# Smaller hidden slices for the feed-forward layers, with the hidden buffer moved into scoped pools and deeper weight-side buffers

A Trainium2 kernel in Tile, reviewed for correctness before it was run.

## The reference

~~~python
import jax, jax.numpy as jnp
from jax import lax
import numpy as np
D_MODEL = 2048
BATCH = 1
SEQ = 256
DEPTH = 2
CHUNK = 64
EPS = 1e-6
N_EVEN = (DEPTH + 1) // 2
N_ODD = DEPTH // 2
GMLP_BLOCK = 128
A_HEADS = 8
A_HEAD_DIM = D_MODEL // 2 // A_HEADS
D_A = A_HEADS * A_HEAD_DIM
POOL_WINDOWS = (2, 4, 8, 16)
B_GROUPS = len(POOL_WINDOWS)
B_GROUP_DIM = D_MODEL // 2 // B_GROUPS
D_B = B_GROUPS * B_GROUP_DIM
C_HEADS = 16
Q_LORA = 512
KV_LORA = 512
NOPE_DIM = 128
ROPE_DIM = 64
V_DIM = 128
ROPE_THETA = 10000.0
Q_BLOCK = 128
D_FF = -(-8 * D_MODEL // (3 * 256)) * 256
kernel_name = "hybrid_gmlp_pool_mla_stream_trunk"
def rmsnorm(x, g):
    xf = x.astype(jnp.float32)
    y = xf * lax.rsqrt(jnp.mean(xf * xf, axis=-1, keepdims=True) + EPS)
    return (y * g.astype(jnp.float32)).astype(x.dtype)
def apply_rope(x, cos, sin):
    xf = x.astype(jnp.float32)
    half = x.shape[-1] // 2
    x1, x2 = xf[..., :half], xf[..., half:]
    return jnp.concatenate([x1 * cos - x2 * sin, x2 * cos + x1 * sin], axis=-1).astype(x.dtype)
def gmlp_mixer(uv, g_v, w_s, b_s):
    B_, S_, _ = uv.shape
    uv = jax.nn.gelu(uv)
    u, v = uv[..., :D_A], uv[..., D_A:]
    v = rmsnorm(v, g_v)
    nb = S_ // GMLP_BLOCK
    v = v.reshape(B_, nb, GMLP_BLOCK, A_HEADS, A_HEAD_DIM)
    pos_chunk = jnp.arange(GMLP_BLOCK) // CHUNK
    mask = (pos_chunk[None, :] <= pos_chunk[:, None]).astype(w_s.dtype)
    w = w_s * mask[None]
    mix = jnp.einsum('hts,bnshd->bnthd', w, v) + jnp.swapaxes(b_s, 0, 1)[None, None, :, :, None]
    return u * mix.reshape(B_, S_, D_A)
def multi_scale_pool(z, w_pool, scale):
    B_, S_, _ = z.shape
    zg = z.reshape(B_, S_, B_GROUPS, B_GROUP_DIM)
    cs = jnp.cumsum(zg.astype(jnp.float32), axis=1)
    cs = jnp.pad(cs, ((0, 0), (1, 0), (0, 0), (0, 0)))
    t1 = jnp.arange(1, S_ + 1)
    outs = []
    for g, win in enumerate(POOL_WINDOWS):
        c = cs[:, :, g]
        lo = jnp.pad(c, ((0, 0), (win - 1, 0), (0, 0)))[:, :S_]
        cnt = jnp.minimum(t1, win).astype(jnp.float32)[None, :, None]
        outs.append((c[:, 1:] - lo) / cnt)
    pooled = jnp.stack(outs, axis=2)
    d = (pooled - zg.astype(jnp.float32)).astype(z.dtype)
    y = jnp.einsum('bsgc,gcd->bsgd', d, w_pool).reshape(B_, S_, D_B)
    return y * scale
def mla(h, w_in_c, g_cq, g_ckv, w_uq, w_ukv, w_out_c, cos, sin):
    B_, S_, _ = h.shape
    p = h @ w_in_c
    c_q = p[..., :Q_LORA]
    c_kv = p[..., Q_LORA:Q_LORA + KV_LORA]
    k_rope = apply_rope(p[..., Q_LORA + KV_LORA:], cos, sin)
    q = (rmsnorm(c_q, g_cq) @ w_uq).reshape(B_, S_, C_HEADS, NOPE_DIM + ROPE_DIM)
    q_nope = q[..., :NOPE_DIM]
    q_rope = apply_rope(q[..., NOPE_DIM:], cos[:, None, :], sin[:, None, :])
    kv = (rmsnorm(c_kv, g_ckv) @ w_ukv).reshape(B_, S_, C_HEADS, NOPE_DIM + V_DIM)
    k_nope, v = kv[..., :NOPE_DIM], kv[..., NOPE_DIM:]
    nq = S_ // Q_BLOCK
    key_chunk = jnp.arange(S_) // CHUNK
    sm_scale = (NOPE_DIM + ROPE_DIM) ** -0.5
    def to_blocks(t):
        return jnp.moveaxis(t.reshape(B_, nq, Q_BLOCK, *t.shape[2:]), 1, 0)
    def attend(args):
        qn, qr, blk = args
        s = (jnp.einsum('bqhd,bkhd->bhqk', qn, k_nope)
             + jnp.einsum('bqhr,bkr->bhqk', qr, k_rope)).astype(jnp.float32) * sm_scale
        q_chunk = (blk * Q_BLOCK + jnp.arange(Q_BLOCK)) // CHUNK
        mask = key_chunk[None, :] <= q_chunk[:, None]
        s = jnp.where(mask[None, None], s, -jnp.inf)
        pr = jax.nn.softmax(s, axis=-1).astype(v.dtype)
        return jnp.einsum('bhqk,bkhd->bqhd', pr, v)
    o = lax.map(attend, (to_blocks(q_nope), to_blocks(q_rope), jnp.arange(nq)))
    o = jnp.moveaxis(o, 0, 1).reshape(B_, S_, C_HEADS * V_DIM)
    return o @ w_out_c
def swiglu(h, w_gate, w_up, w_down):
    return (jax.nn.silu(h @ w_gate) * (h @ w_up)) @ w_down
def setup_inputs(seed: int = 0) -> dict:
    key = jax.random.key(seed)
    ks = jax.random.split(key, 24)
    f32 = jnp.float32
    def w(k, shape, fan_in):
        return jax.random.normal(k, shape, f32) * (fan_in ** -0.5)
    def gain(k, shape):
        return 1.0 + 0.05 * jax.random.normal(k, shape, f32)
    return {
        'x': jax.random.normal(ks[0], (BATCH, SEQ, D_MODEL), f32),
        'g_mix': gain(ks[1], (DEPTH, D_MODEL)),
        'g_ffn': gain(ks[2], (DEPTH, D_MODEL)),
        'g_final': gain(ks[3], (D_MODEL,)),
        'w_in_ab': w(ks[4], (N_EVEN, D_MODEL, 2 * D_A + D_B), D_MODEL),
        'g_v': gain(ks[5], (N_EVEN, D_A)),
        'w_s': w(ks[6], (N_EVEN, A_HEADS, GMLP_BLOCK, GMLP_BLOCK), GMLP_BLOCK),
        'b_s': 1.0 + 0.1 * jax.random.normal(ks[7], (N_EVEN, A_HEADS, GMLP_BLOCK), f32),
        'w_pool': w(ks[8], (N_EVEN, B_GROUPS, B_GROUP_DIM, B_GROUP_DIM), B_GROUP_DIM),
        'pool_scale': 1.0 + 0.1 * jax.random.normal(ks[9], (N_EVEN, D_B), f32),
        'w_out_ab': w(ks[10], (N_EVEN, D_A + D_B, D_MODEL), D_A + D_B),
        'w_in_c': w(ks[11], (N_ODD, D_MODEL, Q_LORA + KV_LORA + ROPE_DIM), D_MODEL),
        'g_cq': gain(ks[12], (N_ODD, Q_LORA)),
        'g_ckv': gain(ks[13], (N_ODD, KV_LORA)),
        'w_uq': w(ks[14], (N_ODD, Q_LORA, C_HEADS * (NOPE_DIM + ROPE_DIM)), Q_LORA),
        'w_ukv': w(ks[15], (N_ODD, KV_LORA, C_HEADS * (NOPE_DIM + V_DIM)), KV_LORA),
        'w_out_c': w(ks[16], (N_ODD, C_HEADS * V_DIM, D_MODEL), C_HEADS * V_DIM),
        'w_gate': w(ks[17], (DEPTH, D_MODEL, D_FF), D_MODEL),
        'w_up': w(ks[18], (DEPTH, D_MODEL, D_FF), D_MODEL),
        'w_down': w(ks[19], (DEPTH, D_FF, D_MODEL), D_FF),
    }
def reference(x, g_mix, g_ffn, g_final, w_in_ab, g_v, w_s, b_s, w_pool, pool_scale, w_out_ab,
              w_in_c, g_cq, g_ckv, w_uq, w_ukv, w_out_c, w_gate, w_up, w_down):
    S_ = x.shape[1]
    pos = jnp.arange(S_, dtype=jnp.float32)
    inv_freq = ROPE_THETA ** (-jnp.arange(0, ROPE_DIM, 2, dtype=jnp.float32) / ROPE_DIM)
    ang = pos[:, None] * inv_freq[None, :]
    cos, sin = jnp.cos(ang), jnp.sin(ang)
    for layer in range(DEPTH):
        i = layer // 2
        h = rmsnorm(x, g_mix[layer])
        if layer % 2 == 0:
            p = h @ w_in_ab[i]
            a = gmlp_mixer(p[..., :2 * D_A], g_v[i], w_s[i], b_s[i])
            b = multi_scale_pool(p[..., 2 * D_A:], w_pool[i], pool_scale[i])
            mix = jnp.concatenate([a, b], axis=-1) @ w_out_ab[i]
        else:
            mix = mla(h, w_in_c[i], g_cq[i], g_ckv[i], w_uq[i], w_ukv[i], w_out_c[i], cos, sin)
        x = x + mix
        x = x + swiglu(rmsnorm(x, g_ffn[layer]), w_gate[layer], w_up[layer], w_down[layer])
    return rmsnorm(x, g_final)
_drawn_inputs = setup_inputs
def setup_inputs(seed=0):
    import zlib
    import numpy as np
    out = dict(_drawn_inputs(seed))
    spreads = {}
    factors = {'g_v': 3.106, 'g_cq': 8.0, 'g_ckv': 6.845}
    for name, (base, spread) in spreads.items():
        noise = np.random.default_rng([zlib.crc32(name.encode()), seed]).standard_normal(out[name].shape)
        drawn = base * np.exp(spread * noise) if base else spread * noise
        out[name] = __import__('jax').numpy.asarray(drawn.astype(out[name].dtype))
    for name, factor in factors.items():
        out[name] = (out[name] * factor).astype(out[name].dtype)
    return out
~~~

## The kernel before

This version passed the check below.

~~~python
from contextlib import ExitStack
import concourse.bass as bass
import concourse.tile as tile
from concourse import mybir
from concourse._compat import with_exitstack
from concourse.masks import make_identity
F32 = mybir.dt.float32
F32R = mybir.dt.float32r
AF = mybir.ActivationFunctionType
ALU = mybir.AluOpType
AX = mybir.AxisListType
P = 128
D = 2048
T = 256
KD = D // P
DFF = 5632
NF = DFF // P
PARTS = (4, 4, 3)
SEVEN = (2, 4, 6, 7)
EIGHT = tuple(j for j in range(KD // 2) if j not in SEVEN)
AHEAD = 2
EPS = 1e-6
NH = 16
SM = (128 + 64) ** -0.5
WIN = (2, 4, 8, 16)
SPLIT = 1024
@with_exitstack
def trunk(ctx: ExitStack, tc: tile.TileContext, a: dict, out: bass.AP):
    nc = tc.nc
    pool = lambda name, bufs, **kw: ctx.enter_context(tc.tile_pool(name=name, bufs=bufs, **kw))
    const = pool("const", 1)
    big = pool("big", 1)
    raws = pool("raws", 3)
    whs = pool("whs", 6)
    wls = pool("wls", 6)
    evs = pool("evs", 7)
    stat = pool("stat", 2)
    ps_mm = pool("ps_mm", 4, space=bass.MemoryType.PSUM)
    ps_sm = pool("ps_sm", 4, space=bass.MemoryType.PSUM)
    def stage(**bufs):
        st = ExitStack()
        return st, *(st.enter_context(tc.tile_pool(name=n, bufs=b)) for n, b in bufs.items())
    def ev(shape, dtype=F32):
        return evs.tile([P, *shape], dtype, name="ev")
    x = big.tile([P, 2, D], F32, name="x")
    xs = big.tile([P, KD, 2 * T], F32R, name="xs")
    pending = []
    gains = const.tile([P, a["gains"].shape[1]], F32, name="gains")
    nc.scalar.dma_start(out=gains, in_=a["gains"])
    cnt = const.tile([P, 16], F32, name="cnt")
    g_at = {}
    at = 0
    for name, n in GAINS:
        g_at[name] = at
        at += n
    def gain(name, i):
        return gains[:, g_at[name] + i:g_at[name] + i + 1]
    ones = const.tile([P, P], F32, name="ones")
    nc.vector.memset(ones, 1.0)
    ident = const.tile([P, P], F32, name="ident")
    make_identity(nc, ident)
    mhalf = const.tile([P, 2], F32, name="mhalf")
    nc.vector.memset(mhalf, -0.5)
    half = const.tile([P, 2], F32, name="half")
    nc.vector.memset(half, 0.5)
    warm = const.tile([P, 1], F32, name="warm")
    nc.scalar.activation(out=warm, in_=ones[:, 0:1], func=AF.Gelu_apprx_tanh)
    ps = ps_sm.tile([P, 512], F32, name="sm")
    for _ in range(10):
        nc.tensor.matmul(ps[:, :P], lhsT=ones, rhs=ones, start=True, stop=True)
    def split_weights(src, n):
        raw = raws.tile([P, 2 * SPLIT], F32, name="raw")
        nc.sync.dma_start(out=raw[:, :n], in_=src)
        return split_raw(raw, n)
    def split_raw(raw, n, step=SPLIT):
        parts = []
        for o in range(0, n, step):
            m = min(step, n - o)
            wh = whs.tile([P, SPLIT], F32R, name="wh")
            wl = wls.tile([P, SPLIT], F32R, name="wl")
            nc.scalar.activation(out=wh[:, :m], in_=raw[:, o:o + m], func=AF.Copy)
            nc.vector.tensor_tensor(out=wl[:, :m], in0=raw[:, o:o + m], in1=wh[:, :m].bitcast(F32), op=ALU.subtract)
            parts.append((wh, wl, m))
        return parts
    def column(w, nk, moving):
        ps = ps_mm.tile([P, 2 * T], F32, name="mm")
        k = 0
        for o in range(0, nk * P, 2 * SPLIT):
            n = min(2 * SPLIT, nk * P - o)
            for wh, wl, m in split_weights(w[:, o:o + n], n):
                for j in range(m // P):
                    product(ps, wh[:, j * P:(j + 1) * P], wl[:, j * P:(j + 1) * P], moving[:, k, :], k == 0, k == nk - 1)
                    k += 1
                    if k % 4 == 0:
                        next_pending()
        return ps
    def next_pending(n=1):
        for _ in range(min(n, len(pending))):
            pending.pop(0)()
    def product(ps, wh, wl, mv, first, last):
        if last and not first:
            nc.tensor.matmul(ps[:, :T], lhsT=wl, rhs=mv[:, :T], start=False, stop=False)
            nc.tensor.matmul(ps, lhsT=wh, rhs=mv, start=False, stop=True)
        else:
            nc.tensor.matmul(ps, lhsT=wh, rhs=mv, start=first, stop=False)
            nc.tensor.matmul(ps[:, :T], lhsT=wl, rhs=mv[:, :T], start=False, stop=last)
    def short_product(ps, wh, wl, mv, first, last):
        nc.tensor.matmul(ps[:, :T], lhsT=wh, rhs=mv[:, :T], start=first, stop=False)
        nc.tensor.matmul(ps[:, :T], lhsT=wh, rhs=mv[:, T:], start=False, stop=False)
        nc.tensor.matmul(ps[:, :T], lhsT=wl, rhs=mv[:, :T], start=False, stop=last)
    def columns(w, nk, nm, moving):
        per = (2 * SPLIT) // (nk * P)
        for m0 in range(0, nm, per):
            n = min(per, nm - m0)
            parts = split_weights(w[:, m0 * nk * P:(m0 + n) * nk * P], n * nk * P)
            for i in range(n):
                ps = ps_mm.tile([P, 2 * T], F32, name="mm")
                for k in range(nk):
                    o = (i * nk + k) * P
                    wh, wl, _ = parts[o // SPLIT]
                    s = slice(o % SPLIT, o % SPLIT + P)
                    short_product(ps, wh[:, s], wl[:, s], moving[:, k, :], k == 0, k == nk - 1)
                yield m0 + i, ps[:, :T]
    def gather_halves(ps):
        c = ev([T])
        nc.scalar.activation(out=c, in_=ps[:, T:], func=AF.Copy)
        s = ev([T])
        nc.vector.tensor_tensor(out=s, in0=ps[:, :T], in1=c, op=ALU.add)
        return s
    def split_into(dst, src, scale=None):
        if scale is None:
            nc.scalar.activation(out=dst[:, :T], in_=src, func=AF.Copy)
            nc.vector.tensor_tensor(out=dst[:, T:], in0=src, in1=dst[:, :T].bitcast(F32), op=ALU.subtract)
        else:
            nc.scalar.activation(out=dst[:, :T], in_=src, func=AF.Copy, scale=scale)
            nc.vector.scalar_tensor_tensor(out=dst[:, T:], in0=src, scalar=scale, in1=dst[:, :T].bitcast(F32),
                                           op0=ALU.mult, op1=ALU.subtract)
    def add_square(acc, src, first):
        if first:
            nc.scalar.activation(out=acc, in_=src, func=AF.Square)
        else:
            sq = ev([T])
            nc.scalar.activation(out=sq, in_=src, func=AF.Square)
            nc.vector.tensor_tensor(out=acc, in0=acc, in1=sq, op=ALU.add)
    def rstd_of(accs, n):
        ps = ps_sm.tile([P, 512], F32, name="sm")
        for t in range(2):
            for i, acc in enumerate(accs):
                nc.tensor.matmul(ps[:, t:t + 1], lhsT=acc[:, t * P:(t + 1) * P], rhs=ones[:, 0:1], start=i == 0, stop=i == len(accs) - 1)
        v = stat.tile([P, 2], F32, name="rstd_v")
        nc.vector.tensor_scalar(out=v, in0=ps[:, :2], scalar1=1.0 / n, scalar2=EPS, op0=ALU.mult, op1=ALU.add)
        tok = stat.tile([P, 2], F32, name="rtok")
        nc.gpsimd.tensor_tensor(out=tok, in0=v, in1=mhalf, op=ALU.pow)
        return tok
    def spread(tok):
        ps = ps_sm.tile([P, 512], F32, name="sm")
        for t in range(2):
            nc.tensor.matmul(ps[:, t * P:(t + 1) * P], lhsT=tok[:, t:t + 1].broadcast_to([P, P]), rhs=ident, start=True, stop=True)
        return ps[:, :T]
    def kept(ps, scale=1.0):
        r = qpool.tile([P, T], F32, name="rstd")
        nc.scalar.activation(out=r, in_=ps, func=AF.Copy, scale=scale)
        return r
    def token_product(ps, hi, lo, wh, wl, first, last):
        nc.tensor.matmul(ps, lhsT=hi, rhs=wh, start=first, stop=False)
        nc.tensor.matmul(ps, lhsT=hi, rhs=wl, start=False, stop=False)
        nc.tensor.matmul(ps, lhsT=lo, rhs=wh, start=False, stop=last)
    def block(parts, i):
        wh, wl, _ = parts[i // 2]
        s = slice(i % 2 * 512, i % 2 * 512 + 512)
        return wh[:, s], wl[:, s]
    def token_halves(nk, moving, evict, chunks):
        held = []
        for t in range(2):
            ps = ps_mm.tile([P, 512], F32, name="mm")
            for k in range(nk):
                if t == 0 and k % 4 == 0:
                    held.append(next(chunks))
                hi = moving[:, k, t * P:(t + 1) * P]
                lo = moving[:, k, T + t * P:T + (t + 1) * P]
                token_product(ps, hi, lo, *block(held[k // 4], k % 4), k == 0, k == nk - 1)
            evict(t, ps)
    def token_major(w, k0, nk, blocks, moving, evict, chunks=None):
        for c in blocks:
            pss = [ps_mm.tile([P, 512], F32, name="mm") for _ in range(2)]
            for i in range(0, nk, 4):
                if chunks is None:
                    parts = split_weights(w[c, :, (k0 + i) * 512:(k0 + i + 4) * 512], 2048)
                else:
                    parts = next(chunks)
                for k in range(i, i + 4):
                    wh, wl = block(parts, k - i)
                    for t in range(2):
                        hi = moving[:, k, t * P:(t + 1) * P]
                        lo = moving[:, k, T + t * P:T + (t + 1) * P]
                        token_product(pss[t], hi, lo, wh, wl, k == 0, k == nk - 1)
                next_pending(2)
            evict(c, pss)
    def turned(src, put):
        pt = ps_sm.tile([P, 512], F32, name="sm")
        for j in range(2):
            for t in range(2):
                o = j * T + t * P
                nc.tensor.transpose(pt[:, o:o + P], src(t, j), ident)
        put(pt)
    def into_trunk(w, k0, nk, moving, g, sums, chunks=None, scaled=None):
        def turn(m, src):
            def put(pt):
                for j in range(2):
                    split_into(xs[:, m + j, :], pt[:, j * T:(j + 1) * T], gain(g, m + j))
            def put_pair(pt):
                xg = ev([2, T])
                for j in range(2):
                    nc.scalar.activation(out=xg[:, j, :], in_=pt[:, j * T:(j + 1) * T], func=AF.Copy, scale=gain(g, m + j))
                seven = m // 2 in SEVEN
                if seven:
                    a11, a21, a12, a22 = xg[:, 0, :P], xg[:, 0, P:], xg[:, 1, :P], xg[:, 1, P:]
                    f = ev([3, P])
                    s1, s2, s4 = (f[:, i, :] for i in range(3))
                    nc.vector.tensor_tensor(out=s1, in0=a21, in1=a22, op=ALU.add)
                    nc.vector.tensor_tensor(out=s2, in0=s1, in1=a11, op=ALU.subtract)
                    nc.vector.tensor_tensor(out=a21, in0=a11, in1=a21, op=ALU.subtract)
                    nc.vector.tensor_tensor(out=s4, in0=a12, in1=s2, op=ALU.subtract)
                nc.scalar.activation(out=xs[:, m:m + 2, :T], in_=xg, func=AF.Copy)
                nc.vector.tensor_tensor(out=xs[:, m:m + 2, T:], in0=xg, in1=xs[:, m:m + 2, :T].bitcast(F32), op=ALU.subtract)
                if not seven:
                    return
                q = scaled["forms"][:, SEVEN.index(m // 2), :, :, :]
                nc.scalar.activation(out=q[:, 0, :, :], in_=f, func=AF.Copy)
                nc.vector.tensor_tensor(out=q[:, 1, :, :], in0=f, in1=q[:, 0, :, :].bitcast(F32), op=ALU.subtract)
            turned(src, put_pair if scaled else put)
        def turn_scaled(c):
            xn = []
            def two(m):
                for t in range(2 if m == 0 else 0):
                    e = ev([512])
                    nc.scalar.activation(out=e, in_=x[:, t, c * 512:(c + 1) * 512], func=AF.Copy, scale=scaled["by"][:, t:t + 1])
                    xn.append(e)
                turn(4 * c + m, lambda t, j: xn[t][:, (m + j) * P:(m + j + 1) * P])
            pending.extend([lambda: two(0), lambda: two(2)])
        def evict(c, pss):
            s = slice(c * 512, (c + 1) * 512)
            for t in range(2):
                nc.vector.tensor_tensor(out=x[:, t, s], in0=pss[t], in1=x[:, t, s], op=ALU.add)
            if g is None:
                return
            for t in range(2):
                sq = ev([512])
                nc.scalar.activation(out=sq, in_=x[:, t, s], func=AF.Square, accum_out=sums[:, t, c:c + 1])
            if g == "final":
                for t in range(2):
                    nc.vector.tensor_tensor(out=x[:, t, s], in0=x[:, t, s], in1=gfin[:, s], op=ALU.mult)
            elif scaled is None:
                for m in (4 * c, 4 * c + 2):
                    pending.append(lambda m=m: turn(m, lambda t, j: x[:, t, (m + j) * P:(m + j + 1) * P]))
            elif c == 2:
                scaled["by"], scaled["back"] = trunk_rstd(sums[:, :, :3], 1536, back=True)
                for b in range(3):
                    turn_scaled(b)
            elif c == 3:
                turn_scaled(3)
        if g != "final":
            token_major(w, k0, nk, range(4), moving, evict, chunks)
            return
        def finish(t, ps):
            s = slice(1536, 2048)
            y = x[:, t, s]
            nc.vector.tensor_tensor(out=y, in0=ps, in1=y, op=ALU.add)
            sq = ev([512])
            nc.scalar.activation(out=sq, in_=y, func=AF.Square, accum_out=sums[:, t, 3:4])
            v = stat.tile([P, 1], F32, name="rstd_s")
            nc.vector.tensor_reduce(out=v, in_=sums[:, t, :], axis=AX.X, op=ALU.add)
            nc.vector.tensor_scalar(out=v, in0=v, scalar1=1.0 / D, scalar2=EPS, op0=ALU.mult, op1=ALU.add)
            r = stat.tile([P, 1], F32, name="rtok")
            nc.gpsimd.tensor_tensor(out=r, in0=v, in1=mhalf[:, 0:1], op=ALU.pow)
            for c in (0, 2, 1, 3):
                z = x[:, t, c * 512:(c + 1) * 512]
                if c < 2:
                    nc.scalar.activation(out=z, in_=z, func=AF.Copy, scale=r)
                elif c == 2:
                    nc.vector.tensor_scalar(out=z, in0=z, scalar1=r, scalar2=None, op0=ALU.mult)
                else:
                    nc.vector.scalar_tensor_tensor(out=z, in0=z, scalar=r, in1=gfin[:, s], op0=ALU.mult, op1=ALU.mult)
                nc.sync.dma_start(out=out[:, t, c * 512:(c + 1) * 512], in_=z)
        token_major(w, k0, nk, range(3), moving, evict, chunks)
        token_halves(nk, moving, finish, chunks)
    def trunk_rstd(sums, n=D, back=False):
        v = stat.tile([P, 2], F32, name="rstd_s")
        nc.vector.tensor_reduce(out=v, in_=sums, axis=AX.X, op=ALU.add)
        nc.vector.tensor_scalar(out=v, in0=v, scalar1=1.0 / n, scalar2=EPS, op0=ALU.mult, op1=ALU.add)
        tok = stat.tile([P, 2], F32, name="rtok")
        nc.gpsimd.tensor_tensor(out=tok, in0=v, in1=mhalf, op=ALU.pow)
        if not back:
            return tok
        inv = stat.tile([P, 2], F32, name="rback")
        nc.gpsimd.tensor_tensor(out=inv, in0=v, in1=half, op=ALU.pow)
        return tok, inv
    def hidden():
        return big.tile([P, KD, 2 * T], F32R, name="hid")
    def forms():
        return big.tile([P, len(SEVEN), 2, 3, P], F32R, name="ckv")
    gfin = None
    def token_sums():
        return stat.tile([P, 2, 4], F32, name="tsum")
    vg = big.tile([P, 2, 1024], F32, name="ckv")
    vss = stat.tile([P, 2, 2], F32, name="vss")
    sums = big.tile([P, 8 + KD, T], F32, name="hid")
    acc, sq, xin = sums[:, :4, :], sums[:, 4:8, :], sums[:, 8:, :]
    pss = [[ps_mm.tile([P, 512], F32, name="mm") for t in range(2)] for c in range(2)]
    for k0 in range(0, KD, 2):
        raw = raws.tile([P, 2 * SPLIT], F32, name="raw")
        if k0 == 0:
            for k in range(2):
                nc.sync.dma_start(out=xin[:, k, :], in_=a["x"][:, k, :])
                for c in range(2 * k, 2 * k + 2):
                    nc.sync.dma_start(out=raw[:, c * 512:(c + 1) * 512], in_=a["w_v0"][0][:, c * 512:(c + 1) * 512])
        else:
            nc.sync.dma_start(out=xin[:, k0:k0 + 2, :], in_=a["x"][:, k0:k0 + 2, :])
            nc.sync.dma_start(out=raw, in_=a["w_v0"][k0 // 2])
        step = SPLIT if k0 else 512
        for k in (k0, k0 + 1):
            split_into(xs[:, k, :], xin[:, k, :], gain("mix0", k))
            parts = split_raw(raw[:, (k - k0) * 1024:(k - k0 + 1) * 1024], 1024, step)
            for c in range(2):
                wh, wl, _ = parts[c * 512 // step]
                s = slice(c * 512 % step, c * 512 % step + 512)
                for t in range(2):
                    hi = xs[:, k, t * P:(t + 1) * P]
                    lo = xs[:, k, T + t * P:T + (t + 1) * P]
                    nc.tensor.matmul(pss[c][t], lhsT=hi, rhs=wh[:, s], start=k == 0, stop=False)
                    nc.tensor.matmul(pss[c][t], lhsT=hi, rhs=wl[:, s], start=False, stop=False)
                    nc.tensor.matmul(pss[c][t], lhsT=lo, rhs=wh[:, s], start=False, stop=k == KD - 1)
        if k0 % 4 == 2:
            xk = xin[:, k0 - 2:k0 + 2, :]
            if k0 == 2:
                nc.scalar.activation(out=acc, in_=xk, func=AF.Square)
            else:
                nc.scalar.activation(out=sq, in_=xk, func=AF.Square)
                nc.vector.tensor_tensor(out=acc, in0=acc, in1=sq, op=ALU.add)
    nc.vector.tensor_tensor(out=acc[:, :2, :], in0=acc[:, :2, :], in1=acc[:, 2:, :], op=ALU.add)
    nc.vector.tensor_tensor(out=acc[:, 0, :], in0=acc[:, 0, :], in1=acc[:, 1, :], op=ALU.add)
    rtok = rstd_of([acc[:, 0, :]], D)
    rx = None
    for c in range(2):
        for t in range(2):
            s = slice(c * 512, (c + 1) * 512)
            nc.scalar.activation(out=vg[:, t, s], in_=pss[c][t], func=AF.Gelu_apprx_tanh, scale=rtok[:, t:t + 1])
            sq = ev([512])
            gone = nc.scalar.activation(out=sq, in_=vg[:, t, s], func=AF.Square, accum_out=vss[:, t, c:c + 1])
    with tc.issue_after(gone.ins):
        nc.scalar.dma_start(out=cnt, in_=a["cnt"])
        nc.scalar.dma_start(out=x, in_=a["xt"])
    vv = stat.tile([P, 2], F32, name="vv")
    nc.vector.tensor_tensor(out=vv, in0=vss[:, :, 0], in1=vss[:, :, 1], op=ALU.add)
    nc.vector.tensor_scalar(out=vv, in0=vv, scalar1=1.0 / 1024, scalar2=EPS, op0=ALU.mult, op1=ALU.add)
    vr = stat.tile([P, 2], F32, name="vr")
    nc.gpsimd.tensor_tensor(out=vr, in0=vv, in1=mhalf, op=ALU.pow)
    for t in range(2):
        nc.vector.tensor_scalar(out=vg[:, t, :], in0=vg[:, t, :], scalar1=vr[:, t:t + 1], scalar2=None, op0=ALU.mult)
    PAD = 16
    st, att, qpool = stage(att=1, qpool=2)
    pa = att.tile([P, 2, PAD + T], F32, name="pa")
    pb = att.tile([P, 2, PAD + T], F32, name="pb")
    nc.vector.memset(pa[:, :, :PAD], 0.0)
    nc.vector.memset(pb[:, :, :PAD], 0.0)
    ab = hidden()
    diff = big.tile([P, 4, 2 * T], F32R, name="sums")
    def pool_group(g, z):
        cur, step = z, 1
        for nxt in (pa, pb, pa, pb)[:g + 1]:
            nc.vector.tensor_tensor(out=nxt[:, :, PAD:], in0=cur[:, :, PAD:], in1=cur[:, :, PAD - step:PAD + T - step], op=ALU.add)
            cur, step = nxt, 2 * step
        win = WIN[g]
        d = att.tile([P, 2, T], F32, name="dd")
        nc.vector.scalar_tensor_tensor(out=d, in0=cur[:, :, PAD:], scalar=1.0 / win, in1=z[:, :, PAD:], op0=ALU.mult, op1=ALU.subtract)
        h = stat.tile([P, 2, 16], F32, name="head")
        for i in range(2):
            nc.vector.tensor_tensor(out=h[:, i, :win], in0=cur[:, i, PAD:PAD + win], in1=cnt[:, :win], op=ALU.mult)
            nc.vector.tensor_tensor(out=d[:, i, :win], in0=h[:, i, :win], in1=z[:, i, PAD:PAD + win], op=ALU.subtract)
            split_into(diff[:, 2 * (g % 2) + i, :], d[:, i, :])
    def pool_product(g):
        parts = split_weights(a["w_pool"][:, g * 512:(g + 1) * 512], 512)
        wh, wl, _ = parts[0]
        for i in range(2):
            ps = ps_mm.tile([P, 2 * T], F32, name="mm")
            for k in range(2):
                s = slice((i * 2 + k) * P, (i * 2 + k + 1) * P)
                short_product(ps, wh[:, s], wl[:, s], diff[:, 2 * (g % 2) + k, :], k == 0, k == 1)
            m = 2 * g + i
            split_into(ab[:, 8 + m, :], ps[:, :T], gain("pool", m))
    for g in range(4):
        z = qpool.tile([P, 2, PAD + T], F32, name="qn")
        nc.vector.memset(z[:, :, :PAD], 0.0)
        for i in range(2):
            ps = column(a["w_z0"][2 * g + i], KD, xs)
            if rx is None:
                rx = kept(spread(rtok))
            s = gather_halves(ps)
            nc.vector.tensor_tensor(out=z[:, i, PAD:], in0=s, in1=rx, op=ALU.mult)
        pool_group(g, z)
        if g:
            pool_product(g - 1)
    for m in range(8):
        wb = ev([2, P])
        nc.scalar.dma_start(out=wb, in_=a["w_s"][m])
        nc.gpsimd.memset(wb[64:128, 0, 0:64], 0.0)
        ps = column(a["w_u0"][m], KD, xs)
        if m == 1:
            pool_product(3)
        s = gather_halves(ps)
        nc.vector.tensor_tensor(out=s, in0=s, in1=rx, op=ALU.mult)
        u = ev([T])
        nc.scalar.activation(out=u, in_=s, func=AF.Gelu_apprx_tanh)
        mix = ps_sm.tile([P, 512], F32, name="sm")
        for t in range(2):
            nc.tensor.matmul(mix[:, t * P:(t + 1) * P], lhsT=vg[:, t, m * P:(m + 1) * P], rhs=wb[:, 0, :], start=True, stop=True)
        y = ev([T])
        for t in range(2):
            nc.vector.scalar_tensor_tensor(out=y[:, t * P:(t + 1) * P], in0=mix[:, t * P:(t + 1) * P], scalar=gain("v", m),
                                           in1=wb[:, 1, :], op0=ALU.mult, op1=ALU.add)
        nc.vector.tensor_tensor(out=y, in0=y, in1=u, op=ALU.mult)
        split_into(ab[:, m, :], y)
    st.close()
    sums, scaled = token_sums(), {"forms": forms()}
    into_trunk(a["w_o0"], 0, KD, ab, "ffn0", sums, scaled=scaled)
    def quad_seven(raw):
        sums = big.tile([P, 2048], F32, name="sums")
        sub = lambda out, p, q: nc.vector.tensor_tensor(out=out, in0=p, in1=q, op=ALU.subtract)
        b = [raw[:, i * 512:(i + 1) * 512] for i in range(4)]
        t1, t3, t2, t4 = (sums[:, i * 512:(i + 1) * 512] for i in range(4))
        sub(sums[:, :1024], raw[:, 512:1536], raw[:, :1024])
        parts = split_raw(raw[:, 1024:], 1024)
        nc.vector.tensor_tensor(out=t2, in0=t3, in1=b[0], op=ALU.add)
        sub(t4, b[3], t2)
        parts += split_raw(raw[:, :512], 512)
        parts += split_raw(sums[:, :1024], 1024)
        parts += split_raw(sums[:, 1024:], 1024)
        return dict(zip(("b22", "b21", "b11", "", "t1", "t3", "t2", "t4"), (block(parts, i) for i in range(8))))
    def quad_eight(raw, wl, high):
        parts = split_raw(raw, SPLIT)
        wh = high.tile([P, SPLIT], F32R, name="whx")
        nc.scalar.activation(out=wh, in_=raw[:, SPLIT:], func=AF.Copy)
        parts.append((wh, wl, SPLIT))
        return dict(zip(("b11", "b12", "b22", "b21"), (block(parts, i) for i in range(4))))
    def chunks_of(layer, low, high):
        wgu, wd = a[f"w_gu{layer}"], a[f"w_d{layer}"]
        todo = []
        at = 0
        for n in PARTS:
            for c in range(at, at + n):
                for j in range(KD // 2):
                    todo.append((wgu[c, j], "seven" if j in SEVEN else "eight"))
            for c in range(4):
                for i in range(0, 4 * n, 4):
                    todo.append((wd[c, :, (4 * at + i) * 512:(4 * at + i + 4) * 512], "plain"))
            at += n
        def load(src, kind):
            raw = raws.tile([P, 2 * SPLIT], F32, name="raw")
            nc.sync.dma_start(out=raw, in_=src)
            if kind != "eight":
                return raw, kind, None
            wl = low.tile([P, SPLIT], F32R, name="wlx")
            nc.scalar.activation(out=wl, in_=raw[:, SPLIT:], func=AF.Copy, scale=-1.0)
            nc.gpsimd.dma_start(out=wl, in_=src[:, SPLIT:], accum_op=ALU.add)
            return raw, kind, wl
        def split(raw, kind, wl):
            if kind == "plain":
                return split_raw(raw, 2 * SPLIT)
            return quad_seven(raw) if kind == "seven" else quad_eight(raw, wl, high)
        loaded, ready = [], []
        for n in range(len(todo)):
            while len(ready) <= AHEAD and (todo or loaded):
                while todo and len(loaded) < 2:
                    loaded.append(load(*todo.pop(0)))
                ready.append(split(*loaded.pop(0)))
            yield ready.pop(0)
    def feed_forward(layer, sums, scaled, g_next):
        forms = scaled["forms"]
        f = None
        after = token_sums()
        at = 0
        st, hds, low, high = stage(hds=2, low=2, high=1)
        chunks = chunks_of(layer, low, high)
        copy = lambda ps: (e := ev([512]), nc.scalar.activation(out=e, in_=ps, func=AF.Copy))[0]
        add = lambda out, p, q: nc.vector.tensor_tensor(out=out, in0=p, in1=q, op=ALU.add)
        for part, n in enumerate(PARTS):
            hid = hidden()
            for c in range(n):
                c11, c12, c21, c22 = (ps_mm.tile([P, 512], F32, name="mm") for _ in range(4))
                open_ = set()
                def sum_into(ps, left, right, last):
                    token_product(ps, *left, *right, id(ps) not in open_, last)
                    open_.add(id(ps))
                for j in range(KD // 2):
                    w = next(chunks)
                    lasting = j == KD // 2 - 1
                    x11, x21, x12, x22 = ((xs[:, k, t * P:(t + 1) * P], xs[:, k, T + t * P:T + (t + 1) * P])
                                          for k in (2 * j, 2 * j + 1) for t in range(2))
                    if j not in SEVEN:
                        for xk, bg, bu in (((x11, x21), "b11", "b12"), ((x12, x22), "b21", "b22")):
                            for x_t, pg, pu in ((xk[0], c11, c12), (xk[1], c21, c22)):
                                sum_into(pg, x_t, w[bg], False)
                                sum_into(pu, x_t, w[bu], pu is c22 and xk[0] is x12 and j == EIGHT[-1])
                    else:
                        if j == SEVEN[0]:
                            p1, p6, p5, p7 = (ps_sm.tile([P, 512], F32, name="sm") for _ in range(4))
                        q = forms[:, SEVEN.index(j)]
                        s1, s2, s4 = ((q[:, 0, i, :], q[:, 1, i, :]) for i in range(3))
                        sum_into(c11, x12, w["b21"], lasting)
                        sum_into(c12, s4, w["b22"], lasting)
                        sum_into(p1, x11, w["b11"], lasting)
                        sum_into(p5, s1, w["t1"], lasting)
                        sum_into(p7, x21, w["t3"], lasting)
                        sum_into(c21, x22, w["t4"], lasting)
                        sum_into(p6, s2, w["t2"], lasting)
                    if j == SEVEN[0] - 1:
                        next_pending(len(pending))
                    if j == EIGHT[-1]:
                        e22 = copy(c22)
                if f is None:
                    f = stat.tile([P, 2], F32, name="factor")
                    nc.vector.tensor_tensor(out=f, in0=trunk_rstd(sums), in1=scaled["back"], op=ALU.mult)
                e11, e12, e21, u2 = copy(c11), copy(c12), copy(c21), copy(p6)
                u4 = ev([512])
                add(e11, p1, e11)
                add(u2, p1, u2)
                add(u4, p5, u2)
                add(u2, p7, u2)
                add(e21, u2, e21)
                add(u2, p5, u2)
                add(e12, u4, e12)
                add(e22, u2, e22)
                hd = []
                for t, (g, u) in enumerate(((e11, e12), (e21, e22))):
                    nc.scalar.activation(out=g, in_=g, func=AF.Silu, scale=f[:, t:t + 1])
                    h = hds.tile([P, 512], F32, name="hd")
                    nc.vector.scalar_tensor_tensor(out=h, in0=u, scalar=f[:, t:t + 1], in1=g, op0=ALU.mult, op1=ALU.mult)
                    hd.append(h)
                for m in (0, 2):
                    def put(pt, hid=hid, m=4 * c + m):
                        pair = hid[:, m:m + 2, :]
                        src = pt.rearrange("p (j t) -> p j t", j=2)
                        nc.scalar.activation(out=pair[:, :, :T], in_=src, func=AF.Copy)
                        nc.vector.tensor_tensor(out=pair[:, :, T:], in0=src, in1=pair[:, :, :T].bitcast(F32), op=ALU.subtract)
                    pending.append(lambda m=m, hd=hd, put=put: turned(lambda t, j: hd[t][:, (m + j) * P:(m + j + 1) * P], put))
            final = part == len(PARTS) - 1
            if final and g_next == "final":
                nonlocal gfin
                gfin = big.tile([P, D], F32, name="sums")
                nc.scalar.dma_start(out=gfin, in_=a["g_final"].broadcast_to([P, D]))
            into_trunk(None, 0, 4 * n, hid, g_next if final else None, after, chunks)
            at += n
        st.close()
        return after
    sums = feed_forward(0, sums, scaled, "mix1")
    def rotated(s):
        y = ev([T])
        for f, t in ((slice(0, 64), slice(64, 128)), (slice(64, 128), slice(0, 64))):
            nc.vector.tensor_tensor(out=y[t], in0=s[f], in1=rope_s[f], op=ALU.mult)
        u = ev([T])
        nc.vector.tensor_tensor(out=u, in0=s, in1=rope_c, op=ALU.mult)
        return u, y
    os_ = hidden()
    cq = big.tile([P, 4, 2 * T], F32R, name="sums")
    ckv = big.tile([P, 4, 2 * T], F32R, name="ckv")
    st, att, qpool = stage(att=1, qpool=2)
    rope_c = att.tile([P, T], F32, name="rope_c")
    rope_s = att.tile([P, T], F32, name="rope_s")
    nc.scalar.dma_start(out=rope_c, in_=a["rope_c"])
    nc.scalar.dma_start(out=rope_s, in_=a["rope_s"])
    kz = att.tile([P, 2, T], F32, name="dd")
    nc.vector.memset(kz, 0.0)
    acc_kv = att.tile([P, T], F32, name="pa")
    rx = None
    for m in range(4):
        ps = column(a["w_ckv"][m], KD, xs)
        if m == 0:
            first, tok = ps, trunk_rstd(sums)
            continue
        if m == 1:
            rx = kept(spread(tok))
        for i, p in ((0, first), (1, ps)) if m == 1 else ((m, ps),):
            s = gather_halves(p)
            nc.vector.tensor_tensor(out=s, in0=s, in1=rx, op=ALU.mult)
            split_into(ckv[:, i, :], s, gain("ckv", i))
            add_square(acc_kv, s, i == 0)
    s = gather_halves(column(a["w_kr"], KD, xs))
    nc.vector.tensor_tensor(out=s, in0=s, in1=rx, op=ALU.mult)
    u, y = rotated(s)
    for b in range(4):
        r = slice(32 * b, 32 * b + 32)
        nc.vector.tensor_tensor(out=kz[r, b % 2, :], in0=u[r], in1=y[r], op=ALU.add)
    acc_q = att.tile([P, T], F32, name="pb")
    for m in range(4):
        ps = column(a["w_cq"][m], KD, xs)
        if m == 1:
            rkv_tok = rstd_of([acc_kv], 512)
        if m == 2:
            rkv = kept(spread(rkv_tok))
        s = gather_halves(ps)
        nc.vector.tensor_tensor(out=s, in0=s, in1=rx, op=ALU.mult)
        split_into(cq[:, m, :], s, gain("cq", m))
        add_square(acc_q, s, m == 0)
    kv = big.tile([P, 2 * NH * T], F32, name="xs")
    kn = kv[:, :NH * T].rearrange("p (h t) -> p h t", h=NH)
    vt = kv[:, NH * T:].rearrange("p (t c) -> p t c", t=2)
    for m, ps in columns(a["w_kn"], 4, NH, ckv):
        nc.vector.tensor_tensor(out=kn[:, m, :], in0=ps, in1=rkv, op=ALU.mult)
        if m == 2:
            tok = rstd_of([acc_q], 512)
        if m == 3:
            rqs = kept(spread(tok), SM)
    def evict_v1(c, pss):
        for t in range(2):
            nc.scalar.activation(out=vt[:, t, c * 512:(c + 1) * 512], in_=pss[t], func=AF.Copy, scale=rkv_tok[:, t:t + 1])
    token_major(a["w_v1"], 0, 4, range(4), ckv, evict_v1)
    def scores(h, qn, qr):
        ps = ps_sm.tile([P, 512], F32, name="sm")
        for t in range(2):
            o, n = (0, P) if t == 0 else (P, T)
            q = slice(t * P, (t + 1) * P)
            nc.tensor.matmul(ps[:, o:o + n], lhsT=qn[:, h % 2, q], rhs=kn[:, h, :n], start=True, stop=False)
            nc.tensor.matmul(ps[:, o:o + n], lhsT=qr[:, q], rhs=kz[:, h % 2, :n], start=False, stop=True)
        nc.vector.memset(ps[:64, 64:128], -3.0e38)
        nc.vector.memset(ps[:64, 320:384], -3.0e38)
        mx = stat.tile([P, 2], F32, name="mx")
        nc.vector.tensor_reduce(out=mx[:, 0:1], in_=ps[:, 0:P], axis=AX.X, op=ALU.max, negate=True)
        nc.vector.tensor_reduce(out=mx[:, 1:2], in_=ps[:, P:P + T], axis=AX.X, op=ALU.max, negate=True)
        pr = att.tile([P, 384], F32, name=("pa", "pb")[h % 2])
        sm = stat.tile([P, 2], F32, name="sm")
        nc.scalar.activation(out=pr[:, 0:P], in_=ps[:, 0:P], func=AF.Exp, bias=mx[:, 0:1], accum_out=sm[:, 0:1])
        nc.scalar.activation(out=pr[:, P:384], in_=ps[:, P:384], func=AF.Exp, bias=mx[:, 1:2], accum_out=sm[:, 1:2])
        rs = stat.tile([P, 2], F32, name="rsum")
        nc.vector.reciprocal(out=rs, in_=sm)
        nc.scalar.activation(out=pr[:, 0:P], in_=pr[:, 0:P], func=AF.Copy, scale=rs[:, 0:1])
        nc.scalar.activation(out=pr[:, P:384], in_=pr[:, P:384], func=AF.Copy, scale=rs[:, 1:2])
        return pr
    def transposed(pr):
        pt = ps_sm.tile([P, 512], F32, name="sm")
        for i in range(3):
            nc.tensor.transpose(pt[:, i * P:(i + 1) * P], pr[:, i * P:(i + 1) * P], ident)
        prt = ev([384])
        nc.scalar.activation(out=prt, in_=pt[:, :384], func=AF.Copy)
        return prt
    def values(h, prt):
        o = ps_sm.tile([P, 512], F32, name="sm")
        nc.tensor.matmul(o[:, :T], lhsT=vt[:, 0, h * P:(h + 1) * P], rhs=prt[:, 0:T], start=True, stop=False)
        nc.tensor.matmul(o[:, P:T], lhsT=vt[:, 1, h * P:(h + 1) * P], rhs=prt[:, T:384], start=False, stop=True)
        split_into(os_[:, h, :], o[:, :T])
    q_tiles = columns(a["w_q"], 4, 24, cq)
    queries, probs = {}, {}
    for p in range(10):
        if p < 8:
            qn = qpool.tile([P, 2, T], F32, name="qn")
            qr = qpool.tile([P, T], F32, name="qr")
        prt = {}
        for i in range(3):
            if p < 8:
                m, ps = next(q_tiles)
                if i < 2:
                    nc.vector.tensor_tensor(out=qn[:, i, :], in0=ps, in1=rqs, op=ALU.mult)
                else:
                    s = ev([T])
                    nc.vector.tensor_tensor(out=s, in0=ps, in1=rqs, op=ALU.mult)
                    u, y = rotated(s)
                    nc.vector.tensor_tensor(out=qr, in0=u, in1=y, op=ALU.add)
                    queries[p] = qn, qr
            if i < 2 and p >= 2:
                prt[i] = transposed(probs.pop(2 * p - 4 + i))
            if i < 2 and 1 <= p < 9:
                probs[2 * p - 2 + i] = scores(2 * p - 2 + i, *queries[p - 1])
            if i > 0 and p >= 2:
                values(2 * p - 4 + i - 1, prt[i - 1])
    st.close()
    sums, scaled = token_sums(), {"forms": forms()}
    xs = big.tile([P, KD, 2 * T], F32R, name="xs")
    into_trunk(a["w_o1"], 0, KD, os_, "ffn1", sums, scaled=scaled)
    feed_forward(1, sums, scaled, "final")
GAINS = [("mix0", 16), ("mix1", 16), ("ffn0", 16), ("ffn1", 16), ("v", 8), ("pool", 8), ("cq", 4), ("ckv", 4)]
def _laid_out(i):
    import numpy as np
    def tiles(w):
        k, m = w.shape
        return np.ascontiguousarray(w.reshape(k // P, P, m // P, P).transpose(2, 1, 0, 3))
    def rows(w):
        return np.ascontiguousarray(tiles(w).transpose(1, 0, 2, 3).reshape(P, -1))
    def wide(w):
        k, m = w.shape
        return np.ascontiguousarray(w.reshape(k // P, P, m // 512, 512).transpose(2, 1, 0, 3).reshape(m // 512, P, -1))
    def flat(t):
        return t.reshape(t.shape[0], P, -1)
    def gain(v):
        return v.reshape(-1, P).T
    o = {}
    o["x"] = np.ascontiguousarray(i["x"][0].T.reshape(KD, P, T).transpose(1, 0, 2))
    parts = {"mix0": i["g_mix"][0], "mix1": i["g_mix"][1], "ffn0": i["g_ffn"][0], "ffn1": i["g_ffn"][1],
             "v": i["g_v"][0], "pool": i["pool_scale"][0], "cq": i["g_cq"][0], "ckv": i["g_ckv"][0]}
    o["gains"] = np.ascontiguousarray(np.concatenate([gain(parts[n]) for n, _ in GAINS], axis=1))
    w = i["w_in_ab"][0]
    o["w_u0"], o["w_v0"], o["w_z0"] = flat(tiles(w[:, :1024])), w[:, 1024:2048], flat(tiles(w[:, 2048:]))
    b = np.broadcast_to(i["b_s"][0][:, None, :], (8, P, P))
    o["w_v0"] = np.ascontiguousarray(o["w_v0"].reshape(KD // 2, 2, P, 1024).transpose(0, 2, 1, 3).reshape(KD // 2, P, -1))
    o["w_s"] = np.ascontiguousarray(np.stack([i["w_s"][0].transpose(0, 2, 1), b], axis=2))
    o["w_pool"] = np.ascontiguousarray(np.concatenate([rows(i["w_pool"][0, g]) for g in range(4)], axis=1))
    o["w_o0"] = wide(i["w_out_ab"][0])
    o["g_final"] = i["g_final"][None, :]
    o["xt"] = np.ascontiguousarray(i["x"][0].reshape(2, P, D).transpose(1, 0, 2))
    w = i["w_in_c"][0]
    o["w_cq"], o["w_ckv"] = flat(tiles(w[:, :512])), flat(tiles(w[:, 512:1024]))
    o["w_kr"] = flat(tiles(np.concatenate([w[:, 1024:1056]] * 2 + [w[:, 1056:]] * 2, axis=1)))[0]
    w = i["w_uq"][0].reshape(512, NH, 192)
    cols = []
    for p in range(8):
        cols += [w[:, 2 * p, :128], w[:, 2 * p + 1, :128], *(w[:, h, f:f + 32] for f in (128, 160) for h in (2 * p, 2 * p + 1))]
    o["w_q"] = rows(np.concatenate(cols, axis=1))
    w = i["w_ukv"][0].reshape(512, NH, 256)
    o["w_kn"] = rows(w[:, :, :128].reshape(512, -1))
    o["w_v1"] = wide(w[:, :, 128:].reshape(512, -1))
    o["w_o1"] = wide(i["w_out_c"][0])
    for l in range(2):
        g, u = (i[n][l].reshape(KD // 2, 2, P, DFF // 512, 512) for n in ("w_gate", "w_up"))
        o[f"w_gu{l}"] = np.ascontiguousarray(np.stack([g[:, 0], u[:, 0], u[:, 1], g[:, 1]]).transpose(3, 1, 2, 0, 4)).reshape(DFF // 512, KD // 2, P, -1)
        o[f"w_d{l}"] = wide(i["w_down"][l])
    t = np.arange(T, dtype=np.float32)
    inv = np.float32(10000.0) ** (-np.arange(0, 64, 2, dtype=np.float32) / np.float32(64))
    ang = (t[:, None] * inv[None, :]).astype(np.float32).T
    o["rope_c"] = np.ascontiguousarray(np.tile(np.cos(ang), (4, 1)))
    o["rope_s"] = np.ascontiguousarray(np.concatenate([np.sin(ang)] * 2 + [-np.sin(ang)] * 2))
    o["cnt"] = np.ascontiguousarray(np.broadcast_to(1.0 / np.arange(1, 17, dtype=np.float32), (P, 16)))
    return o
def kernel(**inputs):
    import numpy as np
    import concourse.bacc as bacc
    from concourse.bass_utils import run_bass_kernel_spmd
    laid = _laid_out({k: np.asarray(v) for k, v in inputs.items()})
    nc = bacc.Bacc("TRN2", target_bir_lowering=False, num_devices=1)
    arrays, args = {}, {}
    for name, v in laid.items():
        arrays[f"in_{name}"] = v
        args[name] = nc.dram_tensor(f"in_{name}", v.shape, mybir.dt.from_np(v.dtype), kind="ExternalInput").ap()
    out = nc.dram_tensor("out_0", (P, 2, D), F32, kind="ExternalOutput").ap()
    with tile.TileContext(nc) as tc:
        trunk(tc, args, out)
    r = run_bass_kernel_spmd(nc, [arrays], core_ids=[0])
    y = r.results[0]["out_0"]
    return np.ascontiguousarray(y.transpose(1, 0, 2).reshape(1, T, D))
~~~

## The change

The feed-forward is cut into six slices of at most 1024 hidden columns instead of three of up to 2048, so the transposed hidden buffer needs only 8 row blocks there instead of 16. The `hid` buffer leaves the permanent `big` pool for a `held` pool. That pool is opened at full size around each mixer and at half size inside each feed-forward. The space this frees goes to a third `wlx` slot and a second `whx` slot, so that more weight chunks can be prepared ahead of the tensor engine.

~~~diff
--- before.py
+++ after.py
@@ -14,9 +14,9 @@
 T = 256
 KD = D // P
 DFF = 5632
 NF = DFF // P
-PARTS = (4, 4, 3)
+PARTS = (2,2,2,2,2,1)
 SEVEN = (2, 4, 6, 7)
 EIGHT = tuple(j for j in range(KD // 2) if j not in SEVEN)
 AHEAD = 2
 EPS = 1e-6
@@ -294,18 +294,19 @@
             return tok
         inv = stat.tile([P, 2], F32, name="rback")
         nc.gpsimd.tensor_tensor(out=inv, in0=v, in1=half, op=ALU.pow)
         return tok, inv
-    def hidden():
-        return big.tile([P, KD, 2 * T], F32R, name="hid")
+    def hidden(pool, n=KD):
+        return pool.tile([P, n, 2 * T], F32R, name="hid")
     def forms():
         return big.tile([P, len(SEVEN), 2, 3, P], F32R, name="ckv")
     gfin = None
     def token_sums():
         return stat.tile([P, 2, 4], F32, name="tsum")
+    held, held_pool = stage(held=1)
     vg = big.tile([P, 2, 1024], F32, name="ckv")
     vss = stat.tile([P, 2, 2], F32, name="vss")
-    sums = big.tile([P, 8 + KD, T], F32, name="hid")
+    sums = held_pool.tile([P, 8 + KD, T], F32, name="hid")
     acc, sq, xin = sums[:, :4, :], sums[:, 4:8, :], sums[:, 8:, :]
     pss = [[ps_mm.tile([P, 512], F32, name="mm") for t in range(2)] for c in range(2)]
     for k0 in range(0, KD, 2):
         raw = raws.tile([P, 2 * SPLIT], F32, name="raw")
@@ -362,9 +363,9 @@
     pa = att.tile([P, 2, PAD + T], F32, name="pa")
     pb = att.tile([P, 2, PAD + T], F32, name="pb")
     nc.vector.memset(pa[:, :, :PAD], 0.0)
     nc.vector.memset(pb[:, :, :PAD], 0.0)
-    ab = hidden()
+    ab = hidden(held_pool)
     diff = big.tile([P, 4, 2 * T], F32R, name="sums")
     def pool_group(g, z):
         cur, step = z, 1
         for nxt in (pa, pb, pa, pb)[:g + 1]:
@@ -422,8 +423,9 @@
         split_into(ab[:, m, :], y)
     st.close()
     sums, scaled = token_sums(), {"forms": forms()}
     into_trunk(a["w_o0"], 0, KD, ab, "ffn0", sums, scaled=scaled)
+    held.close()
     def quad_seven(raw):
         sums = big.tile([P, 2048], F32, name="sums")
         sub = lambda out, p, q: nc.vector.tensor_tensor(out=out, in0=p, in1=q, op=ALU.subtract)
         b = [raw[:, i * 512:(i + 1) * 512] for i in range(4)]
@@ -478,14 +480,14 @@
         forms = scaled["forms"]
         f = None
         after = token_sums()
         at = 0
-        st, hds, low, high = stage(hds=2, low=2, high=1)
+        st, held_pool, hds, low, high = stage(held=1, hds=2, low=3, high=2)
         chunks = chunks_of(layer, low, high)
         copy = lambda ps: (e := ev([512]), nc.scalar.activation(out=e, in_=ps, func=AF.Copy))[0]
         add = lambda out, p, q: nc.vector.tensor_tensor(out=out, in0=p, in1=q, op=ALU.add)
         for part, n in enumerate(PARTS):
-            hid = hidden()
+            hid = hidden(held_pool, 4 * PARTS[0])
             for c in range(n):
                 c11, c12, c21, c22 = (ps_mm.tile([P, 512], F32, name="mm") for _ in range(4))
                 open_ = set()
                 def sum_into(ps, left, right, last):
@@ -559,9 +561,10 @@
             nc.vector.tensor_tensor(out=y[t], in0=s[f], in1=rope_s[f], op=ALU.mult)
         u = ev([T])
         nc.vector.tensor_tensor(out=u, in0=s, in1=rope_c, op=ALU.mult)
         return u, y
-    os_ = hidden()
+    held, held_pool = stage(held=1)
+    os_ = hidden(held_pool)
     cq = big.tile([P, 4, 2 * T], F32R, name="sums")
     ckv = big.tile([P, 4, 2 * T], F32R, name="ckv")
     st, att, qpool = stage(att=1, qpool=2)
     rope_c = att.tile([P, T], F32, name="rope_c")
@@ -674,8 +677,9 @@
     st.close()
     sums, scaled = token_sums(), {"forms": forms()}
     xs = big.tile([P, KD, 2 * T], F32R, name="xs")
     into_trunk(a["w_o1"], 0, KD, os_, "ffn1", sums, scaled=scaled)
+    held.close()
     feed_forward(1, sums, scaled, "final")
 GAINS = [("mix0", 16), ("mix1", 16), ("ffn0", 16), ("ffn1", 16), ("v", 8), ("pool", 8), ("cq", 4), ("ckv", 4)]
 def _laid_out(i):
     import numpy as np
~~~

## The check

The check is the build for the chip, then a run in the instruction-level simulator with its race detector on. The run must end, and the outputs must be finite and agree with the reference within bounds. The ways it can end:

A. it passes
B. a data race: two accesses to the same memory (SBUF, PSUM or DRAM) that nothing orders, a PSUM bank conflict among them
C. a semaphore race: a wait that different increments can meet, or an increment or clear that is not ordered with a wait and can change what the wait sees
D. deadlock or hang: instructions wait on each other for ever, whether the build finds the cycle, the simulator stops, or the run times out
E. NaN or inf turns up in an output or on the way
F. wrong values: finite, but they differ from the reference by more than the check allows
G. a read of memory that was never written or still holds another tile's data, or an access out of bounds
H. the build refuses the kernel: no space, an operand or instruction that the hardware rules do not allow, or a check of the builder such as low-precision accumulation
I. the chip stops the program with an error

## The review, before the run

**Pool scoping.** `held` opens after the permanent pools. The `att`/`qpool` stage opens above it and closes first, and `held.close()` comes after the `into_trunk` that last reads `ab` or `os_`. The feed-forward's stage is opened and closed as a whole. Nesting is last-in, first-out everywhere. The closures still in `pending` across `held.close()` touch `x`, `xs`, `forms` and `evs`, never `ab` or `os_`. Safe.

**SBUF space per partition.**
- `big` without `hid` is 16+32+12+8 = 68 KiB.
- `raws`, `whs` and `wls` are 24 KiB each, and `evs` is 14 KiB.
- `const` and `stat` are about 2.5 KiB together, for a total near 156.5 KiB.
- The feed-forward adds hid 16, hds 4, low 12 and high 8 KiB, giving about 196.5 KiB.
- The mixers add 32 KiB plus about 13 KiB, giving about 201 KiB.

All of this is under the roughly 208 KiB that the Trainium skill's SBUF page gives as usable. Safe.

**Chunk order.** `chunks_of` walks the same `PARTS`, which sum to 11. It yields 88 gate/up chunks and 44 down chunks in the order of use. For n=1, `token_halves` takes one chunk at t=0 and reuses it at t=1. Safe.

**Indices.** `4 * PARTS[0]` = 8 blocks, and the largest `4 * c + m + j` is 7. Safe.

**PSUM.** Four `mm` and four `sm` banks are used as before. Accumulation groups start through `open_` or `k == 0`, unchanged.

**Weight slots.** Only `low` and `high` grow. No new wait cycle appears among raw, wh, wl, wlx and whx.

**Who writes `hid`, and when.** This place deserves the least trust. Column block c's transposes are not emitted where they are defined. They are queued with `pending.append(lambda m=m, hd=hd, put=put: turned(...))`, two closures per c. They are drained in two places:
- `if j == SEVEN[0] - 1: next_pending(len(pending))`, which runs at j=1 of the following c.
- `next_pending(2)` in `token_major`, which runs after the four k products of a chunk.

The last c of a part therefore always enters `into_trunk` with its two closures still queued.

- n=4 or 3 (old): chunk i=0 reads k 0..3, written by c=0 and already drained. `next_pending(2)` then emits the last c's writes before i=4(n-1) reads them. Correct.
- n=2: i=0 reads k 0..3, drained at j=1 of c=1. `next_pending(2)` writes k 4..7, and i=4 then reads them. Correct, with no margin left.
- n=1 (the new sixth part): c=0 is also the last c. The drain at its j=1 precedes the appends. `into_trunk(None, 0, 4, hid, ...)` goes straight to `token_major`, where i=0 takes `next(chunks)`, which drains nothing. It then issues `token_product` on `moving[:, k, ...]` for k 0..3. Both closures that fill those four blocks run only afterwards.

Thus in part six the first output block (c=0) reads a fresh `hid` tile that no instruction has written. Tile derives dependencies from the order of the code. It sees these matmuls as reads with no producer and makes the later puts wait for them as write-after-read, so it cannot repair the order. The only `hid` slot last held part five's tile, so its bytes belong to an earlier tile. The simulator refuses such a read.

Output blocks c=1..3 would be correct. Layer 0 reaches the fault first, and layer 1 repeats it.

**Alternatives.** Because a slot is given at the first write, the build might instead report that the read and the write wait on each other, or reject the unplaced tile. If the read were let through, the result would be stale finite values or NaN.

**Numerics.** Splitting the down sum into six partial additions into `x` in fp32 is harmless.

Chances: A 4%, B 2%, C 1%, D 10%, E 4%, F 6%, G 66%, H 6%, I 1%.

Forecast: G

## The result

The version read memory that it had not written, or went out of bounds.

~~~text
RuntimeError: Attempt to read data for sbuf tensor hid_7328 (id: 1248) accessed memory that's potentially conflicting with
  - hid_6321 (line 299, id: 1071)
~~~

## The repair

A later version passed the same check. Against the failing version:

~~~diff
--- before.py
+++ after.py
@@ -15,7 +15,7 @@
 KD = D // P
 DFF = 5632
 NF = DFF // P
-PARTS = (2,2,2,2,2,1)
+PARTS = (3,3,3,2)
 SEVEN = (2, 4, 6, 7)
 EIGHT = tuple(j for j in range(KD // 2) if j not in SEVEN)
 AHEAD = 2
~~~

## Why

**The fault.** The list `PARTS = (2,2,2,2,2,1)` gives the sixth part a single column block, and the way `hid` is filled cannot serve a part of one block.

Each block c does not write its transposed hidden rows where it computes them. It queues two closures with `pending.append(lambda m=m, hd=hd, put=put: turned(...))`. They run at `if j == SEVEN[0] - 1: next_pending(len(pending))` (j = 1 of the next block), or at `next_pending(2)` in `token_major`. The second place comes after the four k products of a chunk.

The last block of every part therefore enters `into_trunk` with its two closures still queued. With n blocks, `for i in range(0, nk, 4)` runs n trips, since nk = 4n.

- For n = 2, trip i=0 reads k 0..3, which block 0 filled at j = 1 of block 1. `next_pending(2)` then emits the writes of k 4..7, and trip i=4 reads them.
- For n = 1, trip i=0 is the only trip. Its matmuls read `hid` k 0..3 before `next_pending(2)` emits the writes of those same rows.

Tile takes dependencies from the order in which the code issues instructions, so it sees reads with no earlier write. The `held` pool has one buffer, so the bytes still belong to the previous part's tile. The message names such a pair of `hid` tiles: a read of `hid_7328` that conflicts with `hid_6321`.

**Which parts the names belong to.** The numbers fit two consecutive parts, if the name suffix counts instructions and tiles together. That reading is inferred, not stated by the tool. A middle part of two blocks issues:

- 360 gate/up and 192 down matmuls;
- 144 loads and splits for gate/up chunks and 40 for plain chunks;
- 58 copies, adds, activations and transposes, and 8 evictions.

That makes 802 instructions. It also makes 205 tiles, and 802 + 205 = 1007 = 7328 − 6321. Of the 205 tiles, 28 are in PSUM, which leaves 177 = 1248 − 1071, the difference of the ids. Among neighbouring parts, only the fifth and sixth end in a part with n = 1. The sixth part of the second layer has at least ten parts of two blocks before it, about 10,070, so 7328 is too small for it, and the fault lies in layer 0.

**The repair.** `PARTS = (3,3,3,2)` is the only changed line. Every part now has at least two blocks. The last block's rows are read no earlier than trip i = 4(n−1) ≥ 4, and the `next_pending(2)` of trip i=0 comes before it. The missing write is supplied in time, so this is a cure for this kernel and does not merely quiet the check.

It does not remove the hidden rule, however. A part of one block would break again. Draining `pending` before `into_trunk` when n is 1 would lift the rule (not run).

The line also raises `4 * PARTS[0]` from 8 to 12 blocks, so `hid` grows from 16 to 24 KiB per partition. That has nothing to do with the fault, and the passing run shows that it fits. The pool scoping, `low=3` and `high=2` stay as they were and are not implicated.

**Not settled.** No run shows what values the early read would give if it were let through.

## On a chip

The code says it would do harm: nothing orders the writes of the sixth part's four hidden row blocks before the matmuls of output block 0 that read them, so output block 0 would most likely be summed from part five's hidden values, finite but wrong, with no error. This rests on the order of the code and on the single `held` buffer; no chip run is shown.

## The review in hindsight

The review was right in letter, cause and place. The deciding step was to ask of each part size when the last block's queued closures run, and to work it through for n = 4 or 3, n = 2 and n = 1: "i=0 takes `next(chunks)`, which drains nothing." From there it named the sixth part, the first output block, layer 0 and part five's tile as the old owner of the bytes, and the message, read as above, fits; it does not show the output block.

It also kept the pool move and the larger `low` and `high` apart from the fault. The repair confirms that, because all of them stay in the passing version. Its remark that n = 2 is "Correct, with no margin left" is supported too: the repaired version ends in a part of two blocks and passes.

One figure is loose: the mixers' "about 13 KiB" fits the first mixer, while the second mixer's `att` and `qpool` come to 15 KiB. The total stays under the limit.

## What to carry to other kernels

When a change alters trip counts in code that defers its writes through a queue, work out for the smallest count when the queue is drained and when the first reader is issued. A drain placed after a trip's reads helps only the later trips, so a loop of one trip gets nothing from it. Tile orders accesses by the order in which the code issues them, and cannot move a late write ahead of its reader.
